# A change to a kernel

A Trainium2 kernel in Tile. Each change is traced through the code before it is run; then its result is given, and at the end why.

## The inputs

From the reference program:

~~~python
D_MODEL = 1024
BATCH = 1
SEQ = 256
DEPTH = 2
N_META = 16
MIX_WIDTH = 512
N_BRANCH = 3
N_Q_HEADS = 8
N_KV_HEADS = 2
HEAD_DIM = 64
Q_GROUP = N_Q_HEADS // N_KV_HEADS
WINDOW = 128
BLOCK = 128
ROPE_THETA = 10000.0
SSM_GROUP_SIZE = 16
SSM_GROUPS = MIX_WIDTH // SSM_GROUP_SIZE
SSM_STATE = 64
DT_MIN = 1e-3
DT_MAX = 1e-1
POOL_WINDOWS = (2, 4, 8, 16)
POOL_GROUP = MIX_WIDTH // len(POOL_WINDOWS)
D_FF = 4 * D_MODEL
EPS = 1e-6
NEG_INF = -1e30
Q_W = N_Q_HEADS * HEAD_DIM
KV_W = N_KV_HEADS * HEAD_DIM
OFF_Q = 0
OFF_K = OFF_Q + Q_W
OFF_V = OFF_K + KV_W
OFF_SSM = OFF_V + KV_W
OFF_POOL = OFF_SSM + MIX_WIDTH
OFF_GATE = OFF_POOL + MIX_WIDTH
D_IN = OFF_GATE + N_BRANCH * D_MODEL
kernel_name = "hybrid_gated_swa_s5_pool_encoder"
~~~

The reference program's inputs, by name, type and shape:

~~~text
x: float32 [1, 256, 1024]
meta_tokens: float32 [16, 1024]
norm_mix: float32 [2, 1024]
w_in: float32 [2, 1024, 4864]
attn_sink: float32 [2, 8]
ssm_lam_re: float32 [2, 2, 32, 64]
ssm_lam_im: float32 [2, 2, 32, 64]
ssm_log_dt: float32 [2, 2, 32]
ssm_b_re: float32 [2, 2, 32, 64, 16]
ssm_b_im: float32 [2, 2, 32, 64, 16]
ssm_c_re: float32 [2, 2, 32, 16, 64]
ssm_c_im: float32 [2, 2, 32, 16, 64]
ssm_d: float32 [2, 512]
ssm_glu_w: float32 [2, 512, 512]
ssm_glu_b: float32 [2, 512]
pool_w: float32 [2, 4, 128, 128]
pool_scale: float32 [2, 512]
w_branch: float32 [2, 3, 512, 1024]
w_out: float32 [2, 1024, 1024]
norm_mlp: float32 [2, 1024]
w_up: float32 [2, 1024, 4096]
w_down: float32 [2, 4096, 1024]
norm_final: float32 [1024]
~~~

## The kernel

This version passes the check below. Parts that the changes do not touch are left out, as marked.

~~~python
import math
from contextlib import ExitStack
import numpy as np
import concourse.bass as bass
import concourse.tile as tile
from concourse import mybir
from concourse._compat import with_exitstack
F32 = mybir.dt.float32
F32R = mybir.dt.float32r
I32 = mybir.dt.int32
AF = mybir.ActivationFunctionType
ALU = mybir.AluOpType
PSUM = bass.MemoryType.PSUM
DRAM = bass.MemoryType.DRAM
P = 128
D = 1024
KT = 8
NT = 272
NM = 16
DEPTH = 2
G = 32
LG = DEPTH * G
T = 4
C = NT // T
HC = C // 2
EPS = 1e-6
MAGIC = 12582912.0
# ... lines 28 to 33 left out
BOOST = 10.0
STEPS = 0
CAP = 1.0
FLAG = 16
LAGT = 1
# ... lines 39 to 42 left out
LAGP = 3
# ... lines 44 to 47 left out
SLAG = 1
ULAG = 3
LAGH = 2
TAIL = 3
AHEAD = 3
SPLIT = 2
WARM = 5
TB = 5
WINDOWS = (2, 4, 8, 16)
TWO_PI = 6.283185
EXP_C = (0.0013814601844534258, 0.008368715218959944, 0.04166838788830009, 0.1666652064534539,
         0.4999999344869878, 1.0)
SIN_C = (-0.00019517298882327887, 0.008332178145231697, -0.16666654943681816)
COS_C = (2.4438451419793905e-05, -0.0013887367514012659, 0.04166664686640138, -0.5)
C_ID, C_ONE, C_J, C_EDGE, C_MASK, C_MMETA = 0, 128, 256, 291, 355, 899
C_W = 1171
B_B, B_C, B_M, B_COS, B_SIN, B_RHO = 0, 1024, 2304, 2560, 2840, 3120
B_W = 3392
def _r(ap):
    return ap.bitcast(F32R)
@with_exitstack
def encoder(ctx: ExitStack, tc: tile.TileContext, a: dict, out: bass.AP):
    nc = tc.nc
    V, S, PO, SY = nc.vector, nc.scalar, nc.gpsimd, nc.sync
    late = []
    class TE:
        @staticmethod
        def matmul(*args, **kw):
            i = nc.tensor.matmul(*args, **kw)
            return tc.keep_in_program_order(i) if late else i
        @staticmethod
        def transpose(*args, **kw):
            i = nc.tensor.transpose(*args, **kw)
            return tc.keep_in_program_order(i) if late else i
    cp = ctx.enter_context(tc.tile_pool(name="cp", bufs=1))
    wp = ctx.enter_context(tc.tile_pool(name="wp", bufs=1))
    sp = ctx.enter_context(tc.tile_pool(name="sp", bufs=1))
    pm = ctx.enter_context(tc.tile_pool(name="pm", bufs=1, space=PSUM))
    dp = ctx.enter_context(tc.tile_pool(name="dp", bufs=1, space=DRAM))
    h = cp.tile([P, KT, NT], F32, name="h")
    xh = cp.tile([P, KT, NT], F32, name="xh")
    xl = cp.tile([P, KT, NT], F32, name="xl")
    consts = cp.tile([P, C_W], F32, name="consts")
    vecs = cp.tile([P, 76], F32, name="vecs")
    ident = consts[:, C_ID : C_ID + P]
    ones = consts[:, C_ONE : C_ONE + P]
    jtab = consts[:, C_J : C_J + HC + 1]
    def gain(n, k):
        return vecs[:, n * KT + k : n * KT + k + 1]
    def glu_b(l, m):
        return vecs[:, 40 + 4 * l + m : 41 + 4 * l + m]
    def pscale(l, m):
        return vecs[:, 48 + 4 * l + m : 49 + 4 * l + m]
    def slots(i, name):
        return cp.tile([P, 8, NT], F32, tag=f"slots{i}", name=name, bufs=1)
    ys = {}
    def ybuf(b, t):
        return ys[b][:, t, :], ys[b][:, 4 + t, :]
    def mm_tile(name):
        return pm.tile([P, 512], F32, tag="mm", name=name, bufs=3)
    def aux_tile(name):
        return pm.tile([P, 512], F32, tag="aux", name=name, bufs=2)
    def tmp(name):
        return sp.tile([P, NT], F32, tag="tmp", name=name, bufs=TB)
# ... lines 112 to 114 left out
    def plan(ap, split=True):
        chunks.append((ap, split))
        return len(chunks) - 1
    WHOLE = {(0, 0), (0, 2)}
    raws = []
    def need(i, pinned=False):
        for j in range(len(raws), min(i + AHEAD + 1, len(chunks))):
            raws.append(wp.tile([P, 8, P], F32, tag="raw", name=f"raw{j}", bufs=3))
            SY.dma_start(raws[j][:, : chunks[j][0].shape[1], :], chunks[j][0])
        for j in range(len(made), min(i + SPLIT + 1, len(chunks))):
            hi, lo = None, raws[j]
            if chunks[j][1]:
                hi = wp.tile([P, 8, P], F32, tag="hi", name=f"hi{j}", bufs=3)
                lo = wp.tile([P, 8, P], F32, tag="lo", name=f"lo{j}", bufs=3)
# ... lines 129 to 137 left out
    def whole(i):
        need(i)
        return made[i]
    def first_need(k):
        need(k - SPLIT, pinned=True)
    def product(ps, ws, xs, start=True, stop=True):
        n = len(ws)
        for i, ((wh, wl), (xa, xb)) in enumerate(zip(ws, xs)):
            TE.matmul(ps, _r(wh), _r(xa), start=start and i == 0, stop=False)
            TE.matmul(ps, _r(wh), _r(xb), start=False, stop=False)
            TE.matmul(ps, _r(wl), _r(xa), start=False, stop=stop and i == n - 1)
    ORDER = ((0, 1, 2, 3), (2, 3, 0, 1))
    plans = {}
    for l in range(DEPTH):
        plans[l, "in"] = [plan(a["w_in"][l, m]) for m in (*ORDER[l], *range(4, 11))]
        plans[l, "pool"] = plan(a["pool_w"][l], split=False)
# ... lines 154 to 184 left out
        def __init__(self, gen, rate, first=False):
            self.gen, self.rate, self.wait, self.credit = gen, rate, 0, 0.0
            side.insert(0 if first else len(side), self)
        def step(self):
            late.append(1)
            try:
                cost, self.wait = next(self.gen)
                self.credit -= cost
            except StopIteration:
                side.remove(self)
            late.pop()
        def run(self, rate):
            self.wait -= 1
            self.credit = min(self.credit + rate, max(rate, CAP))
            while self in side and self.wait <= 0 and self.credit > 0:
                self.step()
        def finish(self):
            while self in side:
                self.step()
    def pump(boost=0.0):
        for e in list(side):
            e.run(boost or e.rate)
    def first_pumps(after):
        with tc.issue_after(after):
            for _ in range(STEPS):
                pump()
    ssq = cp.tile([P, NT], F32, name="ssq")
    def squares(k, t0):
        hk = h[:, k, t0:]
        if k == 0:
            S.activation(ssq[:, t0:], hk, AF.Square)
        else:
            sq = tmp(f"sq{k}")
            S.activation(sq[:, t0:], hk, AF.Square)
            if k == KT - 1:
                return sq
            V.tensor_add(ssq[:, t0:], ssq[:, t0:], sq[:, t0:])
    def feed(n, k, t0):
        hk = h[:, k, t0:]
        S.activation(_r(xh[:, k, t0:]), hk, AF.Copy, scale=gain(n, k))
        V.scalar_tensor_tensor(
            _r(xl[:, k, t0:]), hk, gain(n, k), xh[:, k, t0:], ALU.mult, ALU.subtract
        )
        return squares(k, t0)
    eps = cp.tile([P, 1], F32, name="eps")
    PO.memset(eps, EPS)
    S.activation(ssq[:, 0:1], eps, AF.Abs_reciprocal_sqrt)
    def stats(name, t0, parts=None):
        parts = parts or [ssq]
        ps = aux_tile(f"ss_{name}")[:, t0:NT]
        for i, p_ in enumerate(parts):
            TE.matmul(ps, ones, p_[:, t0:], start=i == 0, stop=i == len(parts) - 1)
        y = sp.tile([P, NT], F32, tag="rstd", name=f"rstd_{name}", bufs=2)
        x, t = tmp(f"nx_{name}")[:, t0:], tmp(f"nt_{name}")[:, t0:]
        yy = y[:, t0:]
        S.activation(yy, ps, AF.Abs_reciprocal_sqrt, scale=1.0 / D, bias=eps)
# ... lines 241 to 247 left out
        return y, ia.ins, iv.ins
    par = {}
    space = []
    def st(n=1):
        k = next(k for k, (_, o) in enumerate(space) if o + n * G <= _.shape[1])
        t_, o = space[k]
        space[k] = (t_, o + n * G)
        t_ = t_[:, o : o + n * G]
        return t_ if n == 1 else t_.rearrange("p (n g) -> p n g", n=n)
# ... lines 257 to 269 left out
        V.tensor_tensor(k, k, k1, ALU.subtract)
        for q in (k1, k):
            V.tensor_scalar(q, q, 127.0, 8388608.0, ALU.add, ALU.mult)
            V.tensor_copy(e.bitcast(I32), q)
            V.tensor_tensor(p, p, e, ALU.mult)
        return p
    def twice(c, s, co, so, w):
        V.scalar_tensor_tensor(so, s, 2.0, c, ALU.mult, ALU.mult)
        V.scalar_tensor_tensor(w, s, -2.0, s, ALU.mult, ALU.mult)
        V.tensor_scalar(co, w, 1.0, None, ALU.add)
    lams = {}
    def params_load(l, eng):
        if l == 0:
            space[:] = [(slots(3, "scratch").rearrange("p s n -> p (s n)"), 0)]
        else:
            space[:] = [
                (sp.tile([P, 1024], F32, tag=f"b{i}", name=f"scratch{i}", bufs=1), 0) for i in (1, 2)
            ]
        lams[l] = st(3)
        eng.dma_start(lams[l], a["lam"][l])
    def ssm_params(l):
        if l not in lams:
            params_load(l, SY)
        lam = lams[l]
        lr, li = lam[:, 0], lam[:, 1]
        m5 = st(5)
        mt = m5[:, 1:]
        if not par:
            par.update(
                f4=cp.tile([P, G], F32, name="f4"),
                f=cp.tile([P, 2, G], F32, name="f"),
                f2=cp.tile([P, 2, 8, 2, 4], F32, name="f2"),
                gt=cp.tile([P, 2, 4, 4, 2, 8], F32, name="gt"),
                bz=cp.tile([P, 2, 8, 48], F32, name="bz"),
                ub=cp.tile([P, 2, 4, 2, C], F32, name="ub"),
                rhos=cp.tile([P, DEPTH, G], F32, name="rhos"),
            )
            PO.memset(par["bz"], 0.0)
            PO.memset(par["ub"], 0.0)
        f4, f, f2, gt = par["f4"], par["f"], par["f2"], par["gt"]
        rho = par["rhos"][:, l]
        dt = exp_acc(lam[:, 2])
        yield 3.0, 0
        x, th = st(), st()
        V.tensor_tensor(x, lr, dt, ALU.mult)
        V.tensor_tensor(th, li, dt, ALU.mult)
        mag = exp_acc(x)
        V.tensor_copy(mt[:, 2], mag)
        V.tensor_tensor(mt[:, 1], mag, mag, ALU.mult)
        V.tensor_tensor(mt[:, 0], mt[:, 1], mag, ALU.mult)
        V.memset(mt[:, 3], 1.0)
        V.tensor_tensor(m5[:, 0], mt[:, 1], mt[:, 1], ALU.mult)
        S.activation(rho, m5[:, 0], AF.Copy)
        yield 3.0, 0
        k, z, s_, c_, w = st(), st(), st(), st(), st()
        V.tensor_scalar(k, th, 1.0 / (2 * math.pi), MAGIC, ALU.mult, ALU.add)
        V.tensor_scalar(k, k, -MAGIC, None, ALU.add)
        c1 = 6.28125
        c2 = float(np.round((2 * math.pi - c1) * 2**22) / 2**22)
        for c in (c1, c2, 2 * math.pi - c1 - c2):
            V.scalar_tensor_tensor(th, k, -c, th, ALU.mult, ALU.add)
        V.tensor_scalar(f4, th, 4.0 / (2 * math.pi), None, ALU.mult)
        V.tensor_scalar(k, f4, MAGIC, -MAGIC, ALU.add, ALU.add)
        V.tensor_tensor(f4, f4, k, ALU.subtract)
        V.tensor_scalar(th, th, 0.25, None, ALU.mult)
        V.tensor_tensor(z, th, th, ALU.mult)
        V.tensor_scalar(s_, z, SIN_C[0], None, ALU.mult)
        for d in SIN_C[1:]:
            V.scalar_tensor_tensor(s_, s_, d, z, ALU.add, ALU.mult)
        V.scalar_tensor_tensor(s_, s_, 1.0, th, ALU.add, ALU.mult)
        V.tensor_scalar(c_, z, COS_C[0], None, ALU.mult)
# ... lines 341 to 343 left out
        yield 3.0, 0
        ct, sn = st(4), st(4)
        s2, c2_ = st(), st()
        twice(c_, s_, c2_, s2, w)
        twice(c2_, s2, ct[:, 0], sn[:, 0], w)
        twice(ct[:, 0], sn[:, 0], ct[:, 1], sn[:, 1], w)
        twice(ct[:, 1], sn[:, 1], ct[:, 3], sn[:, 3], w)
        V.tensor_tensor(ct[:, 2], ct[:, 1], ct[:, 0], ALU.mult)
        V.tensor_tensor(w, sn[:, 1], sn[:, 0], ALU.mult)
        V.tensor_tensor(ct[:, 2], ct[:, 2], w, ALU.subtract)
        V.tensor_tensor(sn[:, 2], sn[:, 1], ct[:, 0], ALU.mult)
        V.tensor_tensor(w, ct[:, 1], sn[:, 0], ALU.mult)
        V.tensor_tensor(sn[:, 2], sn[:, 2], w, ALU.add)
        yield 2.0, 0
        ar, ai, den = st(), st(), st()
        V.tensor_tensor(ar, mag, ct[:, 0], ALU.mult)
        V.tensor_scalar(ar, ar, -1.0, None, ALU.add)
        V.tensor_tensor(ai, mag, sn[:, 0], ALU.mult)
# ... lines 362 to 373 left out
        ffd = dp.tile([P, 2, P], F32, name=f"ffd{l}")
        ff = st(8).rearrange("p (c s) g -> p c s g", c=2)
        us = [st(8).rearrange("p (c s) g -> p c s g", c=2) for _ in range(2)]
        for x, tr, fx in ((us[0], ct, f), (us[1], sn, f[:, ::-1])):
            V.tensor_tensor(
                x, tr.unsqueeze(1).to_broadcast([P, 2, 4, G]), fx.unsqueeze(2).to_broadcast([P, 2, 4, G]), ALU.mult
            )
        for ri in range(2):
# ... lines 382 to 392 left out
        yield 2.0, FLAG
        ps = aux_tile(f"fft{l}")
        fs = temp(f"fs{l}")[:, : 2 * P]
        for ri in range(2):
            TE.transpose(
                ps[:, ri * P : (ri + 1) * P], ff[:, ri].rearrange("p s g -> p (s g)"), ident
            )
        S.activation(fs, ps[:, : 2 * P], AF.Copy)
        S.dma_start(ffd.rearrange("p c n -> p (c n)"), fs)
        par["ffd", l] = ffd
        yield 0.2, 0
        for lo in (0, 64):
            r_ = slice(lo, lo + 64)
            for ri, tr in ((0, ct), (1, sn)):
                o = gt[r_, ri] if lo == 0 else gt[r_, ri, ::-1]
                i0, i1 = (x[r_].rearrange("p e (q g) -> p e q g", q=4) for x in (m5[:, 3::-1], tr))
                V.tensor_tensor(o[:, :, :, 0], i0, i1, ALU.mult)
        for ri, sg in ((0, -1.0), (1, 1.0)):
            S.activation(gt[:, ri, :, :, 1], gt[:, ri, :, :, 0], AF.Copy, scale=sg)
        yield 1.0, 0
    def temp(name):
        return sp.tile([P, 2 * NT], F32, tag="te", name=name, bufs=3)
    prepared = {}
    def prepare(l, q, bun):
        g0 = 8 * q
        nm = f"{l}_{q}"
        f2, bz, gt = par["f2"], par["bz"], par["gt"]
        b1 = sp.tile([P, 1024], F32, tag="b1", name=f"b1{nm}", bufs=1)
        b2 = sp.tile([P, 1024], F32, tag="b2", name=f"b2{nm}", bufs=1)
        cc = sp.tile([P, 384], F32, tag="cc", name=f"cc{nm}", bufs=1)
        bc = sp.tile([P, 256], F32, tag="bc", name=f"bc{nm}", bufs=1)
        fd = par["ffd", l].rearrange("(s q b r) c n -> q b s (r c n)", s=T, q=4, b=2)
        SY.dma_start(cc, a["c_col"][l, q])
        SY.dma_start(bc, a["b_col"][l, q])
        for b in range(2):
            r_ = slice(64 * b, 64 * b + 64)
            SY.dma_start(b1[r_], a["b_row"][l, q, b].unsqueeze(1).to_broadcast([16, T, 1024]))
        for b in range(2):
            r_ = slice(64 * b, 64 * b + 64)
            SY.dma_start(b2[r_], fd[q, b].unsqueeze(0).to_broadcast([16, T, 1024]))
        ang, rr = temp(f"an{nm}")[:, :280], temp(f"rr{nm}")[:, :280]
        av = ang.rearrange("p (g j) -> p g j", g=8)
        f4 = par["f4"][:, g0 : g0 + 8].unsqueeze(2).to_broadcast([P, 8, HC + 1])
        V.tensor_tensor(av, f4, jtab.unsqueeze(1).to_broadcast([P, 8, HC + 1]), ALU.mult)
        V.tensor_scalar(rr, ang, MAGIC, -MAGIC, ALU.add, ALU.add)
        V.tensor_tensor(ang, ang, rr, ALU.subtract)
        S.activation(bun[:, B_SIN : B_SIN + 280], ang, AF.Sin, scale=TWO_PI)
        S.activation(rr, ang, AF.Sin, scale=TWO_PI / 2)
        S.activation(rr, rr, AF.Square)
        S.activation(bun[:, B_COS : B_COS + 280], rr, AF.Copy, scale=-2.0, bias=1.0)
        rho = bun[:, B_RHO : B_RHO + 272].rearrange("p (g j) -> p g j", g=8)
        rh = par["rhos"][:, l, g0 : g0 + 8].unsqueeze(2).to_broadcast([P, 8, HC])
        S.activation(rho, rh, AF.Copy)
        PO.memset(rho[:, :, 0], 0.0)
        yield 1.0, 0
        cv = cc.rearrange("p (x n) -> p x n", n=16)
        cs = bun[:, B_C : B_C + 1280].rearrange("p (c g m) -> p c g m", c=2, g=8)
        cg = bun[:, B_C : B_C + 1280].rearrange("p (x e n) -> p x e n", x=16, e=5)
        S.activation(cg[:, 0:8, 0], cv[:, 0:8], AF.Copy)
        S.activation(cg[:, 8:, 0], cv[:, 8:16], AF.Copy, scale=-1.0)
        ge = [
            gt[:, x, :, q].rearrange("p e c g -> p (c g) e").unsqueeze(3).to_broadcast([P, 16, 4, 16])
            for x in range(2)
        ]
        ce = [cv[:, 8 * x : 8 * x + 16].unsqueeze(2).to_broadcast([P, 16, 4, 16]) for x in range(2)]
        te = bun[:, B_B : B_B + 1024].rearrange("p (x e n) -> p x e n", x=16, e=4)
        o = cg[:, :, 1:]
        V.tensor_tensor(o, ce[0], ge[0], ALU.mult)
        yield 1.2, 0
        V.tensor_tensor(te, ce[1], ge[1], ALU.mult)
        V.tensor_tensor(o, o, te, ALU.subtract)
        yield 2.4, 0
        b1v, b2v = (x.rearrange("p (r c n) -> p r c n", r=4, c=2) for x in (b1, b2))
        bm = bun[:, B_B : B_B + 1024].rearrange("p (r c n) -> p r c n", r=4, c=2)
        bv = bc.rearrange("p (h x n) -> p h x n", h=2, x=8)
        dd = sp.tile([16, 8, 16], F32, tag="dd", name=f"dd{nm}", bufs=1)
        V.tensor_tensor(
            dd, dvec[:, l * G + g0 : l * G + g0 + 8].unsqueeze(2).to_broadcast([16, 8, 16]),
            ident[0:16, 0:16].unsqueeze(1).to_broadcast([16, 8, 16]), ALU.mult,
        )
        td = dp.tile([16, 8, 7, 16], F32, name=f"td{nm}")
        for hb in range(2):
            gs = slice(4 * hb, 4 * hb + 4)
            tq = temp(f"tq{nm}{hb}")
            V.tensor_tensor(
                tq[:, :256].rearrange("p (x y n) -> p x y n", x=2, y=8),
                bv[:, hb].unsqueeze(1).to_broadcast([P, 2, 8, 16]),
                f2[:, :, 2 * q + hb].rearrange("p x c g -> p x (c g)").unsqueeze(3).to_broadcast([P, 2, 8, 16]),
                ALU.mult,
            )
            tv = tq[:, :256].rearrange("p (x c g n) -> p x c g n", x=2, c=2, g=4)
            bt = tq[:, 256:384].rearrange("p (c g n) -> p c g n", c=2, g=4)
            V.tensor_tensor(bt, tv[:, 0], tv[:, 1, ::-1], ALU.add)
            S.activation(bz[0:64, :, gs, 0:16], bt[0:64], AF.Copy)
            S.activation(bz[64:, :, gs, 32:48], bt[64:], AF.Copy)
            c = hb
            te = temp(f"tm{nm}{c}")[:, :512]
            tv = te.rearrange("p (r n) -> p r n", r=4)
            o = bm[:, :, c]
            V.tensor_tensor(o, b1v[:, :, c], b2v[:, :, 0], ALU.mult)
            V.tensor_tensor(tv, b1v[:, :, 1 - c], b2v[:, :, 1], ALU.mult)
            V.tensor_tensor(o, o, tv, ALU.add if c else ALU.subtract)
            yield 2.7, LAGT if hb else 0
        ps = aux_tile(f"tp{nm}")
        for gl in range(4):
            for c in range(2):
                for hb in range(2):
                    g = 4 * hb + gl
                    TE.matmul(
                        ps[64 * hb : 64 * hb + 48, gl * 80 : gl * 80 + 80], bz[:, c, g, :], cs[:, c, g, :],
                        start=c == 0, stop=c == 1,
                    )
        pv = ps[:, :320].rearrange("p (g e n) -> p g e n", g=4, e=5)
        for hb in range(2):
            gs = slice(4 * hb, 4 * hb + 4)
            fw, bw = pv[64 * hb : 64 * hb + 16], pv[64 * hb + 32 : 64 * hb + 48]
            tz = temp(f"td{nm}{hb}")[0:16, :448].rearrange("p (g e n) -> p g e n", g=4, e=7)
            S.activation(tz[:, :, 3:7], fw[:, :, 0:4], AF.Copy)
            S.activation(tz[:, :, 0:3], bw[:, :, 2:5], AF.Copy)
            V.tensor_tensor(dd[:, gs], bw[:, :, 0], dd[:, gs], ALU.add)
            V.tensor_tensor(tz[:, :, 3], tz[:, :, 3], dd[:, gs], ALU.add)
            SY.dma_start(td[:, gs], tz)
        yield 0.5, 0
        mv = bun[:, B_M : B_M + 256].rearrange("(b q s) (r n) -> b s q r n", b=2, s=T, r=4)
        tw = td.rearrange("q (r b) e n -> b q r (e n)", b=2)
        for b in range(2):
            for s in range(T):
                SY.dma_start(mv[b, s], tw[b, :, :, 16 * s : 16 * s + 64])
        prepared[l, q] = True
        yield 0.1, 0
    def bundle(name):
        return sp.tile([P, B_W], F32, tag="bun", name=name, bufs=2)
    bund = dp.tile([2, P, B_W], F32, name="bund")
    dvec = cp.tile([16, LG], F32, name="dvec")
    SY.dma_start(dvec, a["d_vec"])
    PIECES = ((0, B_C), (B_C, B_M), (B_M, B_W))
    buns = {}
    def prep(l):
        yield from ssm_params(l)
        for q in range(4):
            while l == 0 and q >= 2 and q - 2 not in scanned:
                yield 0.0, 1
            bun = bundle(f"b{l}{q}")
            yield from prepare(l, q, bun)
            if l == 0 or q >= 2:
                buns[l, q] = bun
            else:
                for o, e in PIECES:
                    SY.dma_start(bund[q, :, o:e], bun[:, o:e])
    zt = cp.tile([P, 4, NT], F32, name="zt")
    udram = {}
    scanned = set()
    def scan_quarter(l, q):
        nm = f"{l}_{q}"
        while (l, q) not in udram or (l, q) not in prepared:
            yield 0.0, 1
        if (l, q) in buns:
            bun = buns[l, q]
        else:
            bun = bundle(f"b{l}{q}s")
            for o, e in PIECES:
                SY.dma_start(bun[:, o:e], bund[q, :, o:e])
        u = par["ub"][:, q % 2]
        uv = udram[l, q].rearrange("(b r q) (s c) -> b (q s) r c", r=4, b=2, s=T)
        for b in range(2):
            SY.dma_start(u[64 * b : 64 * b + 64, :, b], uv[b])
        yield 0.0, ULAG
        bm = bun[:, B_B : B_B + 1024].rearrange("p (r c n) -> p r c n", r=4, c=2)
        cs = bun[:, B_C : B_C + 1280].rearrange("p (c g m) -> p c g m", c=2, g=8)
        mv = bun[:, B_M : B_M + 256].rearrange("p (r n) -> p r n", r=4)
        cosv = bun[:, B_COS : B_COS + 280].rearrange("p (g j) -> p g j", g=8)
        sinv = bun[:, B_SIN : B_SIN + 280].rearrange("p (g j) -> p g j", g=8)
        rho = bun[:, B_RHO : B_RHO + 272]
        x = sp.tile([P, 1088], F32, tag="sx", name=f"x{nm}", bufs=1)
        z = sp.tile([P, 1096], F32, tag="sz", name=f"z{nm}", bufs=1)
        xv = x.rearrange("p (t g j) -> p t g j", t=4, g=8)
        zv = z.rearrange("p (t m) -> p t m", t=4)
        runs = (slice(0, 4, 3), slice(1, 3))
        def tab(v, gs, t):
            n = len(range(gs.start, gs.stop, gs.step or 1))
            return v[:, gs, :HC].unsqueeze(1).to_broadcast([P, t, n, HC])
        for hb in range(2):
            ps = pm.tile([P, 1024], F32, tag="ll", name=f"l{nm}{hb}", bufs=1)
            for rl in range(2):
                r = 2 * hb + rl
                for c in range(2):
                    for d in range(2):
                        for b in range(2):
                            r_ = slice(64 * b, 64 * b + 64)
                            ub = u[r_, r, b].rearrange("p (s j) -> p s j", s=2)
                            ub = (ub[:, :, ::-1] if d else ub[:, ::-1]) if c else (ub[:, ::-1, ::-1] if d else ub)
                            o = 512 * b + 4 * HC * rl + C * c
                            TE.matmul(
                                ps[64 * d : 64 * d + 64, o : o + C], bm[r_, r, c, 64 * d : 64 * d + 64], ub,
                                start=True, stop=True,
                            )
            gs = slice(4 * hb, 4 * hb + 4)
            o = xv[:, :, gs]
            tv = temp(f"tl{nm}{hb}").rearrange("p (t g j) -> p t g j", t=4, g=4)
            for b in range(2):
                lv = ps[:, 512 * b : 512 * b + 8 * HC].rearrange("p (r t j) -> p t r j", r=2, t=4)
                cb, sb_ = (tab(x, slice(4 * hb + b, 4 * hb + 4, 2), 4) for x in (cosv, sinv))
                V.tensor_tensor(o[:, :, b::2], lv, cb, ALU.mult)
                V.tensor_tensor(tv[:, :, b::2], lv[:, ::-1], sb_, ALU.mult)
            V.tensor_tensor(o[:, 0:2], o[:, 0:2], tv[:, 0:2], ALU.add)
            V.tensor_tensor(o[:, 2:4], o[:, 2:4], tv[:, 2:4], ALU.subtract)
            yield 2.1, (LAGL0, LAGL1)[l] if hb == 0 else 0
        sm = sp.tile([P, 4, 16], F32, tag="sm", name=f"sm{nm}", bufs=1)
        ze, e1, e2, s34 = (sm[:, i].rearrange("p (c g) -> p c g", c=2) for i in range(4))
        n = 8 * HC
        for k in range(2):
# ... lines 604 to 610 left out
            if k == 0:
# ... lines 612 to 614 left out
                V.memset(heads, 0.0)
                c34 = cosv[:, :, HC].unsqueeze(1).to_broadcast([P, 2, 8])
                s34t = sinv[:, :, HC].unsqueeze(1).to_broadcast([P, 2, 8])
                V.tensor_tensor(e1, ze, c34, ALU.mult)
                V.tensor_tensor(e2, ze, s34t, ALU.mult)
                V.tensor_tensor(s34[:, 0], e1[:, 0], e2[:, 1], ALU.subtract)
                V.tensor_tensor(s34[:, 1], e1[:, 1], e2[:, 0], ALU.add)
                g0 = 8 * q
                V.tensor_tensor(
                    e1, s34, par["rhos"][:, l, g0 : g0 + 8].unsqueeze(1).to_broadcast([P, 2, 8]), ALU.mult
                )
                xf = xv[:, runs[1], :, 0]
# ... lines 627 to 633 left out
        st2 = sp.tile([P, 1088], F32, tag="st2", name=f"st2{nm}", bufs=1)
        so = st2.rearrange("p (c g m) -> p c g m", c=2, g=8)
        zc = [
            zv[:, t, 1 : 1 + n].rearrange("p s (g j) -> p s g j", g=8) for t in (slice(0, 2), slice(3, 1, -1))
        ]
        al = slice(0, 8)
        for c in range(2):
            tv = temp(f"tr{nm}{c}").rearrange("p (g s j) -> p s g j", g=8, s=2)
            V.tensor_tensor(sv[:, c], zc[c], tab(cosv, al, 2), ALU.mult)
            V.tensor_tensor(tv, zc[1 - c], tab(sinv, al, 2), ALU.mult)
# ... lines 644 to 646 left out
            yield 1.9, c * (LAGY0, LAGY1)[l]
        ps = aux_tile(f"y{nm}")
        for r in range(4):
            for i in range(3):
                for b in range(2):
                    g = 2 * r + b
                    w_, m_ = (mv[:, r], u[:, r, b]) if i == 0 else (cs[:, i - 1, g, 16:], so[:, i - 1, g])
                    TE.matmul(
                        ps[64 * b : 64 * b + 64, r * C : (r + 1) * C], w_, m_, start=i == 0, stop=i == 2
                    )
        yt = sp.tile([P, NT], F32, tag="yt", name=f"yt{nm}", bufs=1)
        S.activation(yt, ps[:, :NT], AF.Copy)
        yd = dp.tile([P, NT], F32, name=f"yd{nm}")
        SY.dma_start(yd, yt)
        yq = sp.tile([P, T, C], F32, tag="yq", name=f"yq{nm}", bufs=1)
        yv = yd.rearrange("(b t q) (r c) -> b (q r) t c", b=2, t=T, r=4)
        for b in range(2):
            SY.dma_start(yq[64 * b : 64 * b + 64], yv[b])
        S.activation(
            zt[:, q].rearrange("p (c t) -> p c t", t=T), yq.rearrange("p t c -> p c t"), AF.Gelu
# ... lines 667 to 670 left out
    def scans(l):
        scanned.clear()
        for i, q in enumerate(ORDER[l]):
            yield from scan_quarter(l, q)
            if i:
                cold.append(ORDER[l][i - 1])
    def attention(l, kr, qr, vt, waits):
# ... lines 678 to 684 left out
        for gi, (q0, w, mk) in enumerate(groups):
            yps = pm.tile([P, 512], F32, tag="yps", name=f"yps{l}{gi}", bufs=1)
            per = 2 if w == P else 1
            n, hw = 2 * per, per * P
            for tp in range(2 if w == P else 1):
                nm = f"{l}{gi}{tp}"
                sc = sp.tile([P, 4, 4], F32, tag="sc", name=f"sc{nm}", bufs=2)
                mx, nm_, su, es = (sc[:, i, :n].rearrange("p (j t) -> p j t", j=2) for i in range(4))
                if w == P:
                    snk = vecs[:, 56 + 8 * l : 64 + 8 * l].rearrange("p (j t) -> p j t", j=2)
                    snk = snk[:, :, 2 * tp : 2 * tp + 2]
                else:
                    snk = vecs[:, 72 + 2 * l : 74 + 2 * l].rearrange("p (j t) -> p j t", j=2)
                pr = {}
                for t in range(per):
                    pss = [aux_tile(f"s{nm}{j}{t}") for j in range(2)]
                    if w == P:
                        for j in range(2):
                            r_ = slice(64 * j, 64 * j + 64)
                            TE.matmul(
                                pss[j][:, :NT], qr[2 * tp + t][r_, q0 : q0 + P], kr[r_],
                                start=True, stop=True,
                            )
                    else:
                        for tt in range(4):
                            for j in range(2):
                                r_ = slice(64 * j, 64 * j + 64)
                                TE.matmul(
                                    pss[j][32 * tt : 32 * tt + 32, :NT], qr[tt][r_, 0:32], kr[r_],
                                    start=True, stop=True,
                                )
                    for j in range(2):
                        p_ = sp.tile([P, NT], F32, tag="pp", name=f"p{nm}{j}{t}", bufs=4)
                        V.tensor_tensor_reduce(
                            p_, pss[j][:, :NT], mk, 0.125, -3e38, ALU.add, ALU.max, mx[:, j, t : t + 1]
                        )
                        pr[j, t] = p_
# ... lines 722 to 737 left out
                for i in range(4):
                    if prev is not None:
                        k, pts, kn = prev
                        for j in range(2):
                            TE.matmul(
                                yps[64 * j : 64 * j + 64, tp * hw : (tp + 1) * hw],
                                vt[:kn, k, 64 * j : 64 * j + 64], pts[:kn, j * hw : (j + 1) * hw],
                                start=k == 0, stop=k == 2,
                            )
                    if i < 3:
                        k0, kn = tiles[i]
                        pst = aux_tile(f"pt{nm}{i}")
                        for (j, t), p_ in pr.items():
                            o = (j * per + t) * P
                            TE.transpose(pst[:kn, o : o + P], p_[:, k0 : k0 + kn], ident)
                        pts = sp.tile([P, 512], F32, tag="pts", name=f"pts{nm}{i}", bufs=2)
                        S.activation(pts[:kn, : n * P], pst[:kn, : n * P], AF.Copy)
# ... lines 755 to 763 left out
    def pooling(l, i, u, pw, t0):
# ... lines 765 to 767 left out
        while (1 << n_) < w:
            d1, d2 = (1, 0) if n_ == 0 else (1 << (n_ - 1), 1 << (n_ - 1))
            nlo, nhi = lo + d1, hi - d2
            nx = sp.tile([P, NT + 16], F32, tag="pl", name=f"pl{l}{i}{n_}", bufs=2)
# ... lines 772 to 784 left out
        yield 0.6 + 0.35 * n_, LAGP
        ps = aux_tile(f"pps{l}{i}")[:, : NT - t0]
        TE.matmul(ps, pw[i][1], dl[:, t0:], start=True, stop=True)
        hi_, lo_ = ybuf(0, i)
        if (l, 0) in WHOLE:
# ... lines 790 to 796 left out
    with tc.high_priority():
        params_load(0, S)
        for k in range(4):
            SY.dma_start(h[:, 2 * k : 2 * k + 2, :], a["h0"][:, 2 * k : 2 * k + 2, :])
        S.dma_start(consts[:, C_ONE : C_ONE + P], a["consts"][:, C_ONE : C_ONE + P])
        S.dma_start(vecs, a["vecs"])
        warm = slots(1, "warm")
        PO.memset(warm[:, 0], 1.0)
        ps = aux_tile("warm_ps")
# ... lines 806 to 819 left out
    def first(k):
        xn = tmp(f"xn{k}")
        pin(V.tensor_tensor(xn, h[:, k], rstd, ALU.mult))
        S.activation(_r(xh[:, k]), xn, AF.Copy, scale=gain(0, k))
        return xn
    def second(k, xn):
        pin(V.scalar_tensor_tensor(_r(xl[:, k]), xn, gain(0, k), xh[:, k], ALU.mult, ALU.subtract))
# ... lines 827 to 836 left out
    for l in range(DEPTH):
        t0 = 0 if l == 0 else NM
        N = NT - t0
# ... lines 840 to 843 left out
        def scaled(o, ps):
            if rstd is None:
                S.activation(o, ps, AF.Copy)
            else:
                r = rstd[:, NT - ps.shape[1] :] if len(ps.shape) == 2 else rstd.rearrange(
                    "p (c s) -> p s c", s=T)
                V.tensor_tensor(o, ps, r, ALU.mult)
        def proj(i, full=True, name=""):
            ps = mm_tile(f"pj{name}{l}")
            n = NT if full else N
            ws, x_ = need(i), xs if full else xc
            product(ps[:, :n], ws[:4], x_[:4], stop=False)
            pump()
            product(ps[:, :n], ws[4:], x_[4:], start=False)
            return ps[:, :n]
        def evac_u(q, ps):
            ue = tmp(f"ue{l}{q}").rearrange("p (s c) -> p s c", s=T)
            scaled(ue[:, ::-1], ps.rearrange("p (c s) -> p s c", s=T))
            ud = dp.tile([P, NT], F32, name=f"ud{l}{q}")
            S.dma_start(ud, ue.rearrange("p s c -> p (s c)"))
            udram[l, q] = ud
# ... lines 865 to 888 left out
        def rope(ps, o, c0, name):
            n = NT - c0
            xe = tmp(f"xe{name}")[:, :n]
            for p0 in range(0, P, 32):
                S.activation(xe[p0 : p0 + 32], ps[p0 ^ 32 : (p0 ^ 32) + 32], AF.Copy)
            V.tensor_tensor(o[:, c0:], ps, crs[:, c0:], ALU.mult)
            yield 0.4, 1
            V.tensor_tensor(xe, xe, srs[:, c0:], ALU.mult)
            V.tensor_tensor(o[:, c0:], o[:, c0:], xe, ALU.add)
            yield 0.7, 0
        vt = sp.tile([P, 3, P], F32, tag="vt", name=f"vt{l}", bufs=1)
        def values(ps):
            scaled(ve, ps)
            yield 0.1, 1
            vp = aux_tile(f"vp{l}")
            for i, (k0, kn) in enumerate(((0, P), (P, P), (2 * P, NM))):
                TE.transpose(vp[:kn, i * P : (i + 1) * P], ve[:, k0 : k0 + kn], ident)
            S.activation(vt[:, 0:2].rearrange("p i n -> p (i n)"), vp[:, : 2 * P], AF.Copy)
            S.activation(vt[:NM, 2], vp[:NM, 2 * P : 3 * P], AF.Copy)
            yield 0.1, 0
# ... lines 909 to 912 left out
        def urgent(gen):
            e = Side(gen, 5.0, True)
            waits.append(e)
            e.step()
            e.wait += 1
            return e
# ... lines 919 to 929 left out
        for i in range(4):
            ps = proj(plans[l, "in"][10 + i], name=f"p{i}")
            pw = pw or need(plans[l, "pool"])
            u = sp.tile([P, NT + 16], F32, tag="pu", name=f"pu{l}{i}", bufs=2)
# ... lines 934 to 940 left out
        def gate(b, m):
            ps = proj(plans[l, "g", b][m], full=False, name=f"g{b}{m}")
            g = gates[:, m, t0:]
            if rstd is None:
                S.activation(g, ps, AF.Tanh, scale=0.5)
            else:
                V.tensor_tensor(g, ps, rstd[:, t0:], ALU.mult)
                S.activation(g, g, AF.Tanh, scale=0.5)
            pump()
# ... lines 950 to 977 left out
        def split_z(q):
            S.activation(_r(zs[:, q, t0:]), zt[:, q, t0:], AF.Copy)
            V.tensor_sub(_r(zs[:, 4 + q, t0:]), zt[:, q, t0:], zs[:, q, t0:])
# ... lines 981 to 998 left out
        for m2 in range(2):
            gw = need(plans[l, "glu"][m2])
            for i in range(2):
                m = 2 * m2 + i
                ps = mm_tile(f"gl{l}{m}")[:, :N]
                product(ps, [gw[4 * i + q] for q in ORDER[l]], zx)
                tb = tmp(f"gt{l}{m}")[:, t0:]
                hb = sp.tile([P, 1], F32, tag="hb", name=f"hb{l}{m}", bufs=2)
                S.activation(hb, glu_b(l, m), AF.Copy, scale=0.5)
                S.activation(tb, ps, AF.Tanh, scale=0.5, bias=hb)
                V.scalar_tensor_tensor(tb, tb, 1.0, zt[:, m, t0:], ALU.add, ALU.mult)
                hi, lo = ybuf(2, m)
# ... lines 1011 to 1026 left out
        for m in range(8):
# ... lines 1028 to 1030 left out
            sq7 = feed(2 * l + 1, m, t0)
        if l == DEPTH - 1:
            break
        rq = sp.tile([P, NT], F32, tag="rq", name=f"rq{l}", bufs=1)
# ... lines 1035 to 1078 left out
    H = P
# ... lines 1080 to 1082 left out
    gf = slots(4, "gf").rearrange("p s n -> p (s n)")[:, :D]
    SY.dma_start(gf, a["gfin"].to_broadcast([P, D]))
    two = pm.tile([P, 1024], F32, tag="ll", name="acc0", bufs=1)
    accs = [
        [two[:, :512], two[:, 512:]],
        [pm.tile([P, 512], F32, tag="yps", name="acc1", bufs=1), aux_tile("acc2")],
    ]
    def tok(x, b):
        return x[:, NM + H * b : NM + H * b + H]
    def small(name):
        return sp.tile([P, 2], F32, tag="sml", name=name, bufs=12)
    def rsqrt(name, x):
        w = x.shape[1]
        m_, y, t, z = (small(f"{name}{i}")[:, :w] for i in range(4))
        S.activation(y, x, AF.Abs_reciprocal_sqrt, scale=1.0 / D, bias=eps)
        V.tensor_scalar(m_, x, 1.0 / D, EPS, ALU.mult, ALU.add)
        V.tensor_tensor(t, y, y, ALU.mult)
        V.scalar_tensor_tensor(t, t, -0.5, m_, ALU.mult, ALU.mult)
        V.scalar_tensor_tensor(z, t, 1.5, y, ALU.add, ALU.mult)
        return z
    def turned(g):
        b, c = g // 2, g % 2
        ps = mm_tile(f"hT{g}")
        for i in range(4):
            TE.transpose(ps[:, i * P : (i + 1) * P], tok(h[:, 4 * c + i], b), ident)
        S.activation(hT[:, b, 512 * c : 512 * c + 512], ps, AF.Copy)
    stream = iter(plans["mlp"])
    hid = []
    def up(m):
        ps = mm_tile(f"up1{m}")[:, :N]
        product(ps, need(next(stream)), xc)
        re, sq = tmp(f"re1{m}")[:, t0:], tmp(f"rs1{m}")[:, t0:]
        hi, lo = (r[:, m % 8, t0:] for r in ring)
        S.activation(re, ps, AF.Relu)
        S.activation(sq, re, AF.Square)
        S.activation(_r(hi), re, AF.Square)
        V.tensor_tensor(_r(lo), sq, hi, ALU.subtract)
        hid.append(tuple(r[:, m % 8] for r in ring))
    def down(m, ws, b, c):
        (wh, wl), (hi, lo) = ws, hid[m]
        o = accs[b][c]
        for i, (x, w) in enumerate(((hi, wh), (lo, wh), (hi, wl))):
            TE.matmul(
                o, _r(tok(x, b)), _r(w[:, 4 * c : 4 * c + 4].rearrange("p m n -> p (m n)")),
                start=m == 0 and i == 0, stop=m == 31 and i == 2,
            )
    for m in range(LAGH):
        up(m)
    ps = aux_tile("sst")
    for b in range(2):
        for i, p_ in enumerate((ssq, sq7)):
            TE.matmul(ps[:, b : b + 1], tok(p_, b), ones[:, 0:1], start=i == 0, stop=i == 1)
    rm = rsqrt("rm", ps[:, 0:2])
    rq = small("rq")
# ... lines 1137 to 1149 left out
    for b in range(2):
        for c in range(2):
            for e in held[32 - TAIL :]:
                down(*e, b, c)
            cs = slice(512 * c, 512 * c + 512)
            r = res[:, b, cs]
            V.scalar_tensor_tensor(r, accs[b][c], rq[:, b : b + 1], hT[:, b, cs], ALU.mult, ALU.add)
            S.activation(hT[:, b, cs], r, AF.Square, accum_out=st[b][:, c : c + 1])
            if c == 0:
                V.tensor_tensor(hT[:, b, cs], r, gf[:, cs], ALU.mult)
        ss = small(f"ss{b}")
        V.tensor_tensor(ss[:, 0:1], st[b][:, 0:1], st[b][:, 1:2], ALU.add)
# ... lines 1162 to 1164 left out
        V.scalar_tensor_tensor(res[:, b, 512:], res[:, b, 512:], rf, gf[:, 512:], ALU.mult, ALU.mult)
        SY.dma_start(out[H * b : H * b + H, 512:], res[:, b, 512:])
def _tables():
    c = np.zeros((P, C_W), np.float32)
    i = np.arange(P)
    c[:, C_ID : C_ID + P] = np.eye(P)
    c[:, C_ONE : C_ONE + P] = 1.0
    inv = np.float32(10000.0) ** (-np.arange(32, dtype=np.float32) * np.float32(2.0) / np.float32(64.0))
    ang = (np.arange(NT, dtype=np.float32)[None, :] * inv[i % 32][:, None]).astype(np.float32)
    sgn = np.where(i % 64 < 32, -1.0, 1.0)[:, None]
    rope = np.stack([np.cos(ang.astype(np.float64)), sgn * np.sin(ang.astype(np.float64))], axis=1)
    key = np.arange(NT - NM)
    for b in range(2):
# ... lines 1178 to 1182 left out
    for k, w in enumerate(WINDOWS):
        tok = np.concatenate([np.arange(8), np.arange(NT - 8, NT)])
        cnt = np.clip(tok + w // 2, 0, NT) - np.clip(tok - w // 2, 0, NT)
        c[:, C_EDGE + 16 * k : C_EDGE + 16 * k + 16] = (1.0 / cnt.astype(np.float32)).astype(np.float32)
    j = np.arange(HC)
    c[:, C_J : C_J + HC] = j
    c[:, C_J + HC] = HC
    return c, rope.astype(np.float32)
def _pack(w):
    k, m = w.shape
    return w.reshape(k // P, P, m // P, P).transpose(2, 1, 0, 3)
def _layout(i):
    f = {k: np.asarray(v) for k, v in i.items()}
    L = DEPTH
    o = dict(zip(("consts", "rope"), _tables()))
    h0 = np.concatenate([f["meta_tokens"], f["x"][0]], axis=0)
    o["h0"] = h0.T.reshape(KT, P, NT).transpose(1, 0, 2)
    heads = np.concatenate([np.r_[64 * t : 64 * t + 64, 64 * (t + 4) : 64 * (t + 4) + 64] for t in range(4)])
    g = np.arange(512).reshape(4, 4, 2, 16)
    feed = g.transpose(0, 2, 1, 3).reshape(-1)
    chan = g.transpose(0, 2, 3, 1).reshape(-1)
    g0 = 1792
    cols = np.concatenate([
        768 + feed, 512 + np.arange(128), 640 + np.arange(128), heads,
        1280 + np.arange(512), g0 + 2048 + np.arange(1024), g0 + np.arange(1024), g0 + 1024 + np.arange(1024)])
    o["w_in"] = np.stack([_pack(f["w_in"][l][:, cols]) for l in range(L)])
    wb = []
    for l in range(L):
        w = f["w_branch"][l]
        per = []
        for b in (w[2], w[0][heads], w[1][chan]):
            p = _pack(b)
            per.append(p.reshape(4, 2, P, 4, P).transpose(0, 2, 1, 3, 4).reshape(4, P, 8, P))
        wb.append(np.stack(per))
    o["w_br"] = np.stack(wb)
    o["w_out"] = np.stack([_pack(f["w_out"][l]) for l in range(L)])
    o["w_up"] = np.stack([_pack(f["w_up"][l]) for l in range(L)])
    o["w_dn"] = np.stack([
        _pack(f["w_down"][l]).reshape(8, P, 4, 8, P).transpose(0, 2, 1, 3, 4) for l in range(L - 1)])
    o["w_dt"] = f["w_down"][L - 1].reshape(32, P, 8, P)
    o["gfin"] = f["norm_final"].reshape(1, D)
    o["glu_w"] = np.stack([
        _pack(f["ssm_glu_w"][l][chan][:, chan]).reshape(2, 2, P, 4, P).transpose(0, 2, 1, 3, 4).reshape(2, P, 8, P)
        for l in range(L)])
    o["pool_w"] = f["pool_w"].transpose(0, 2, 1, 3)
    v = []
    for n in (f["norm_mix"][0], f["norm_mlp"][0], f["norm_mix"][1], f["norm_mlp"][1], f["norm_final"]):
        v.append(n.reshape(KT, P).T)
    for n in (f["ssm_glu_b"][:, chan], f["pool_scale"]):
        v += [n[l].reshape(4, P).T for l in range(L)]
    v += [np.broadcast_to(f["attn_sink"][l][None], (P, 8)) for l in range(L)]
    v += [np.repeat(f["attn_sink"][l].reshape(2, 4), 32, axis=1).T for l in range(L)]
    o["vecs"] = np.concatenate(v, axis=1)
    ld = np.broadcast_to(f["ssm_log_dt"][..., None], f["ssm_lam_re"].shape)
    lam = np.stack([f["ssm_lam_re"], f["ssm_lam_im"], ld])
    o["lam"] = lam.transpose(1, 2, 4, 0, 3).reshape(L, P, 3, G)
    b = np.stack([f["ssm_b_re"], f["ssm_b_im"]])
    b = b.reshape(2, L, 2, 4, 4, 2, 64, 16)
    o["b_row"] = b.transpose(1, 3, 5, 7, 4, 0, 2, 6).reshape(L, 4, 2, 16, 1024)
    bc = b.reshape(2, L, 2, 4, 2, 4, 64, 16)
    o["b_col"] = bc.transpose(1, 3, 2, 6, 4, 0, 5, 7).reshape(L, 4, P, 256)
    c = np.stack([f["ssm_c_re"], f["ssm_c_im"], f["ssm_c_re"]])
    c = c.reshape(3, L, 2, 4, 8, 16, 64)
    o["c_col"] = c.transpose(1, 3, 2, 6, 0, 4, 5).reshape(L, 4, P, 384)
    o["d_vec"] = f["ssm_d"].reshape(L, G, 16).transpose(2, 0, 1).reshape(16, LG)
    return {k: np.ascontiguousarray(x, dtype=x.dtype) for k, x in o.items()}
def build(arrays):
    import concourse.bacc as _bacc
    nc = _bacc.Bacc("TRN2", target_bir_lowering=False, num_devices=1)
    args = {}
    for name, x in arrays.items():
        args[name] = nc.dram_tensor(
            f"in_{name}_dram", x.shape, mybir.dt.from_np(x.dtype), kind="ExternalInput"
        ).ap()
    out = nc.dram_tensor("out_0_dram", (NT - NM, D), F32, kind="ExternalOutput").ap()
    with tile.TileContext(nc) as tc:
        encoder(tc, args, out)
    return nc
def kernel(**inputs):
    from concourse.bass_utils import run_bass_kernel_spmd as _run
    arrays = _layout(inputs)
    nc = build(arrays)
    r = _run(nc, [{f"in_{k}_dram": x for k, x in arrays.items()}], core_ids=[0])
    got = r.results[0]["out_0_dram"]
    return np.ascontiguousarray(got.reshape(1, NT - NM, D))
~~~

## The check

Each version is built for the chip and then run in the instruction-level simulator with its race detector on. The run must end, and the outputs must be finite and agree with the reference within bounds. A version can fail by a data race, a semaphore race, a deadlock, NaN or inf, wrong values, a read of memory that it has not written, or a refusal by the build. The simulator fills memory that was never written with NaN and refuses most reads of bytes that still belong to an earlier tile. Tile gives a tile its slot at its first write; tiles of one tag take their slots in the order in which the code first writes them, while other ready work may be reordered; a deadlock over slots is found when the kernel is built.

## Change 1, to the kernel above

~~~diff
--- before.py
+++ after.py
@@ -300,11 +300,10 @@
                 f=cp.tile([P, 2, G], F32, name="f"),
                 f2=cp.tile([P, 2, 8, 2, 4], F32, name="f2"),
                 gt=cp.tile([P, 2, 4, 4, 2, 8], F32, name="gt"),
-                bz=cp.tile([P, 2, 8, 48], F32, name="bz"),
+                bz=cp.tile([P, 2, 8, 16], F32, name="bz"),
                 ub=cp.tile([P, 2, 4, 2, C], F32, name="ub"),
                 rhos=cp.tile([P, DEPTH, G], F32, name="rhos"),
             )
-            PO.memset(par["bz"], 0.0)
             PO.memset(par["ub"], 0.0)
         f4, f, f2, gt = par["f4"], par["f"], par["f2"], par["gt"]
         rho = par["rhos"][:, l]
@@ -465,12 +464,12 @@
         b1v, b2v = (x.rearrange("p (r c n) -> p r c n", r=4, c=2) for x in (b1, b2))
         bm = bun[:, B_B : B_B + 1024].rearrange("p (r c n) -> p r c n", r=4, c=2)
         bv = bc.rearrange("p (h x n) -> p h x n", h=2, x=8)
-        dd = sp.tile([16, 8, 16], F32, tag="dd", name=f"dd{nm}", bufs=1)
+        dd = sp.tile([P, 2, 16], F32, tag="dd", name=f"dd{nm}", bufs=1)
         V.tensor_tensor(
-            dd, dvec[:, l * G + g0 : l * G + g0 + 8].unsqueeze(2).to_broadcast([16, 8, 16]),
-            ident[0:16, 0:16].unsqueeze(1).to_broadcast([16, 8, 16]), ALU.mult,
+            dd, dvec[:, l, q].unsqueeze(2).to_broadcast([P, 2, 16]),
+            eye.unsqueeze(1).to_broadcast([P, 2, 16]), ALU.mult,
         )
-        td = dp.tile([16, 8, 7, 16], F32, name=f"td{nm}")
+        td = dp.tile([P, 2, 7, 16], F32, name=f"td{nm}")
         for hb in range(2):
             gs = slice(4 * hb, 4 * hb + 4)
             tq = temp(f"tq{nm}{hb}")
@@ -483,8 +482,7 @@
             tv = tq[:, :256].rearrange("p (x c g n) -> p x c g n", x=2, c=2, g=4)
             bt = tq[:, 256:384].rearrange("p (c g n) -> p c g n", c=2, g=4)
             V.tensor_tensor(bt, tv[:, 0], tv[:, 1, ::-1], ALU.add)
-            S.activation(bz[0:64, :, gs, 0:16], bt[0:64], AF.Copy)
-            S.activation(bz[64:, :, gs, 32:48], bt[64:], AF.Copy)
+            S.activation(bz[:, :, gs], bt, AF.Copy)
             c = hb
             te = temp(f"tm{nm}{c}")[:, :512]
             tv = te.rearrange("p (r n) -> p r n", r=4)
@@ -493,38 +491,40 @@
             V.tensor_tensor(tv, b1v[:, :, 1 - c], b2v[:, :, 1], ALU.mult)
             V.tensor_tensor(o, o, tv, ALU.add if c else ALU.subtract)
             yield 2.7, LAGT if hb else 0
-        ps = aux_tile(f"tp{nm}")
-        for gl in range(4):
+        pss = [aux_tile(f"tp{nm}{d}") for d in range(2)]
+        for rd in range(2):
             for c in range(2):
-                for hb in range(2):
-                    g = 4 * hb + gl
-                    TE.matmul(
-                        ps[64 * hb : 64 * hb + 48, gl * 80 : gl * 80 + 80], bz[:, c, g, :], cs[:, c, g, :],
-                        start=c == 0, stop=c == 1,
-                    )
-        pv = ps[:, :320].rearrange("p (g e n) -> p g e n", g=4, e=5)
-        for hb in range(2):
-            gs = slice(4 * hb, 4 * hb + 4)
-            fw, bw = pv[64 * hb : 64 * hb + 16], pv[64 * hb + 32 : 64 * hb + 48]
-            tz = temp(f"td{nm}{hb}")[0:16, :448].rearrange("p (g e n) -> p g e n", g=4, e=7)
-            S.activation(tz[:, :, 3:7], fw[:, :, 0:4], AF.Copy)
-            S.activation(tz[:, :, 0:3], bw[:, :, 2:5], AF.Copy)
-            V.tensor_tensor(dd[:, gs], bw[:, :, 0], dd[:, gs], ALU.add)
-            V.tensor_tensor(tz[:, :, 3], tz[:, :, 3], dd[:, gs], ALU.add)
-            SY.dma_start(td[:, gs], tz)
+                for ct in range(4):
+                    g = 4 * rd + ct
+                    for d in range(2):
+                        r_ = slice(64 * d, 64 * d + 64)
+                        TE.matmul(
+                            pss[d][32 * ct : 32 * ct + 16, rd * 80 : rd * 80 + 80], bz[r_, c, g], cs[r_, c, g],
+                            start=c == 0, stop=c == 1,
+                        )
+        fw, bw = (x[:, :160].rearrange("p (r e n) -> p r e n", r=2, e=5) for x in pss)
+        tz = temp(f"td{nm}")[:, :224].rearrange("p (r e n) -> p r e n", r=2, e=7)
+        V.tensor_tensor(dd, bw[:, :, 0], dd, ALU.add)
+        S.activation(tz[:, :, 3:7], fw[:, :, 0:4], AF.Copy)
+        S.activation(tz[:, :, 0:3], bw[:, :, 2:5], AF.Copy)
+        V.tensor_tensor(tz[:, :, 3], tz[:, :, 3], dd, ALU.add)
+        SY.dma_start(td, tz)
         yield 0.5, 0
-        mv = bun[:, B_M : B_M + 256].rearrange("(b q s) (r n) -> b s q r n", b=2, s=T, r=4)
-        tw = td.rearrange("q (r b) e n -> b q r (e n)", b=2)
+        mv = bun[:, B_M : B_M + 256].rearrange("(b s q) (x y n) -> b s q x y n", b=2, s=T, x=2, y=2)
+        tw = td.rearrange("(y b q) x e n -> b q x y (e n)", y=2, b=2)
         for b in range(2):
             for s in range(T):
-                SY.dma_start(mv[b, s], tw[b, :, :, 16 * s : 16 * s + 64])
+                for y in range(2):
+                    SY.dma_start(mv[b, s, :, :, y], tw[b, 0:16, :, y, 16 * s : 16 * s + 64])
         prepared[l, q] = True
         yield 0.1, 0
     def bundle(name):
         return sp.tile([P, B_W], F32, tag="bun", name=name, bufs=2)
     bund = dp.tile([2, P, B_W], F32, name="bund")
-    dvec = cp.tile([16, LG], F32, name="dvec")
+    dvec = cp.tile([P, DEPTH, 4, 2], F32, name="dvec")
+    eye = cp.tile([P, 16], F32, name="eye")
     SY.dma_start(dvec, a["d_vec"])
+    SY.dma_start(eye, a["eye"])
     PIECES = ((0, B_C), (B_C, B_M), (B_M, B_W))
     buns = {}
     def prep(l):
@@ -1244,7 +1244,9 @@
     c = np.stack([f["ssm_c_re"], f["ssm_c_im"], f["ssm_c_re"]])
     c = c.reshape(3, L, 2, 4, 8, 16, 64)
     o["c_col"] = c.transpose(1, 3, 2, 6, 0, 4, 5).reshape(L, 4, P, 384)
-    o["d_vec"] = f["ssm_d"].reshape(L, G, 16).transpose(2, 0, 1).reshape(16, LG)
+    d = f["ssm_d"].reshape(L, 4, 2, 4, 16).transpose(3, 4, 0, 1, 2)
+    o["d_vec"] = np.concatenate([d, 0 * d], axis=1).reshape(P, L, 4, 2)
+    o["eye"] = np.tile(np.eye(32, 16, dtype=np.float32), (4, 1))
     return {k: np.ascontiguousarray(x, dtype=x.dtype) for k, x in o.items()}
 def build(arrays):
     import concourse.bacc as _bacc
~~~

### Trace

1. The hunks in order.
- `par["bz"]` shrinks from `[P, 2, 8, 48]` to `[P, 2, 8, 16]` and loses `PO.memset(par["bz"], 0.0)`.
- `dd` goes from `[16, 8, 16]` to `[P, 2, 16]`, built from `dvec[:, l, q]` and a new `eye`. DRAM tile `td` becomes `[P, 2, 7, 16]`.
- The two activations into `bz` become one, `S.activation(bz[:, :, gs], bt, AF.Copy)`.
- One `aux` tile becomes two, `pss[0]` and `pss[1]`. The matmuls now use 64 contraction rows and write 16 partitions at `32 * ct`. Evacuation covers all 128 partitions, with one `tz` and one store.
- `mv` and `tw` get new rearrangements, with 16 DMAs instead of 8.
- `dvec` becomes `[P, DEPTH, 4, 2]`, `eye` is `[P, 16]`, and both are loaded on SY.
- The host builds a new `d_vec` and `eye`.

2. Does the lost memset leave part of `bz` unwritten? For hb=0, `gs` is 0:4; for hb=1, it is 4:8. `bt` is `[P, 2, 4, 16]` and the destination is `[P, 2, 4, 16]`. After both trips all of 2×8×16 is written on 128 partitions, before the matmuls that follow in the generator. The memset existed for the padding columns 16:32 and the other half's columns, which no longer exist. Closed.

3. Are the new host arrays the right shape? `f["ssm_d"].reshape(L, 4, 2, 4, 16).transpose(3, 4, 0, 1, 2)` is (ct, q16, L, quarter, rd). Concatenating zeros on axis 1 gives (4, 32, L, 4, 2), reshaped to (128, 2, 4, 2), which matches `dvec`. `np.tile(np.eye(32, 16), (4, 1))` is (128, 16), which matches `eye`. For partition 32·ct+p with p below 16, `dd` holds d at column p; for p from 16 to 31 both factors are zero. Both are SBUF operands starting at partition 0 and fully loaded by SY. Legal and defined.

4. The matmul loop by hand.
- First trip, rd=0, c=0, ct=0: g=0, d=0 reads `bz[0:64, 0, 0]` (64×16) and `cs[0:64, 0, 0]` (64×80), writing `pss[0][0:16, 0:80]` with start. d=1 uses rows 64:128 and writes `pss[1][0:16, 0:80]`.
- Middle trip, rd=0, c=1, ct=2: g=2, writes `pss[d][64:80, 0:80]`, accumulating.
- Last, rd=1, c=1, ct=3, d=1: g=7, writes `pss[1][96:112, 80:160]`, stop.

Each output stays inside a bank.

5. Could an opening matmul destroy a sum still open? The Trainium skill's PSUM page says `first_mm` clears the bits of a whole bank for the quadrants written. Within one rd, the four ct values own four different quadrants. The rd=1 start at quadrant ct comes after the rd=0, c=1 matmul of that quadrant. Only completed sums lose bits, and their data stays. Closed.

6. Do two row tiles write one bank together? d=0 uses rows 0:64 and only `pss[0]`; d=1 uses rows 64:128 and only `pss[1]`. They are two live `aux` tiles, hence two banks. Closed by `pss[d]`. As for slots, `aux` has `bufs=2`, and the generator does not yield between first write and last read, so no other `aux` tile is written between them. No slot cycle follows.

7. Are all partitions read from the two tiles written? Among the readers are:
`fw, bw = (x[:, :160].rearrange(...) for x in pss)`
`V.tensor_tensor(dd, bw[:, :, 0], dd, ALU.add)`
`S.activation(tz[:, :, 3:7], fw[:, :, 0:4], AF.Copy)`
The reads cover partitions 0 to 127. The writes cover `32 * ct : 32 * ct + 16`, that is 0–15, 32–47, 64–79 and 96–111. Partitions 16–31, 48–63, 80–95 and 112–127 of columns 0:160 have no writer under these tiles.

8. Could the matmul itself fill the rest of the 32-partition quadrant? The stationary operand has 16 columns. The skill's PSUM page states that on the inactive partitions of a written quadrant the bit is set and the data is untouched. So partitions 16–31 keep what the slot held. `aux` slots were used before, for example by `warm_ps` and `fft0`; the transposes into `fft{l}` write columns 0:256 on all 128 partitions. The bytes therefore belong to an earlier tile, or were never written.

9. Does it help that the padding is discarded later? `tw[b, 0:16, :, y, ...]` takes only the first 16 of each 32 rows of `td`, so junk would not reach `bun`. The read itself still happens, in the first `V.tensor_tensor` and both activations. The removed code read `pv[64 * hb : 64 * hb + 16]` and `+ 32 : + 48`, inside its 48 written rows. The zero rows in `d_vec` and `eye` define `dd`, not `bw`. Under the stated check this read is refused at the first `prepare(0, 0)`.

10. The stores and loads after it. `tz` is `[P, 2, 7, 16]`: e 3:7 from `fw`, 0:3 from `bw`, so complete, and `td` is stored whole. With g = 4x+2y+b, r = 2x+y, so `(x y n)` and `(y b q)` agree on r and b. For b=0, s=0, y=0 the destination is `[16, 2, 64]` and the source `[16, 2, 64]`. Shapes match, and all 256 columns on all 128 partitions get covered.

11. Does the partition order match the consumer? The old view was `"(b q s) (r n) -> b s q r n"`, partition 64b+4q+s. The new one is `"(b s q) ..."`, partition 64b+16s+q. In `scan_quarter`, `u` is loaded through `rearrange("(b r q) (s c) -> b (q s) r c")`, partition 4q+s, and that line is unchanged. The matmul with `mv[:, r]` against `u[:, r, b]` contracts partition with partition. At partition 1, `u` holds q=0, s=1 while `mv` now holds s=0, q=1. `b1[r_]`, loaded as `[16, T, 1024]`, also keeps q outer. The local term is therefore permuted, giving finite wrong values if the run got that far.

12. Weighing. Slots, banks, accumulation bits, shapes and host arrays hold. Two faults remain, each independent of schedule: the evacuation reads half of each PSUM quadrant without a writer, and the `mv` partition order disagrees with `u`. The first occurs in `prepare`, before any scan uses `mv`, and stops the run there. The forecast is a read of unwritten or stale PSUM bytes; wrong values would follow behind it.

Verdict before the run: it reads memory that it has not written, or goes out of bounds (chance of passing: 3 in 100).

### Result

The version read memory that it had not written, or went out of bounds.

~~~text
RuntimeError: Attempt to read data for psum tensor tp0_00_910 (id: 25) accessed memory that's potentially conflicting with
  - pps00_874 (line 109, id: 23)
~~~

## Trying a fix

Steps 7 and 8 found it: `tp0_00` is `pss[0]` of `prepare(0, 0)`, and the full-height read reaches unwritten partitions, where `pps00`'s bytes remain. Zero-padding `bz` to 32 columns writes each quadrant whole and keeps the joint evacuation. Step 11's partition order is mended too.

~~~diff
--- before.py
+++ after.py
@@ -301,8 +301,9 @@
                 f2=cp.tile([P, 2, 8, 2, 4], F32, name="f2"),
                 gt=cp.tile([P, 2, 4, 4, 2, 8], F32, name="gt"),
-                bz=cp.tile([P, 2, 8, 16], F32, name="bz"),
+                bz=cp.tile([P, 2, 8, 32], F32, name="bz"),
                 ub=cp.tile([P, 2, 4, 2, C], F32, name="ub"),
                 rhos=cp.tile([P, DEPTH, G], F32, name="rhos"),
             )
+            PO.memset(par["bz"], 0.0)
             PO.memset(par["ub"], 0.0)
         f4, f, f2, gt = par["f4"], par["f"], par["f2"], par["gt"]
@@ -483,5 +484,5 @@
             bt = tq[:, 256:384].rearrange("p (c g n) -> p c g n", c=2, g=4)
             V.tensor_tensor(bt, tv[:, 0], tv[:, 1, ::-1], ALU.add)
-            S.activation(bz[:, :, gs], bt, AF.Copy)
+            S.activation(bz[:, :, gs, 0:16], bt, AF.Copy)
             c = hb
             te = temp(f"tm{nm}{c}")[:, :512]
@@ -500,5 +501,5 @@
                         r_ = slice(64 * d, 64 * d + 64)
                         TE.matmul(
-                            pss[d][32 * ct : 32 * ct + 16, rd * 80 : rd * 80 + 80], bz[r_, c, g], cs[r_, c, g],
+                            pss[d][32 * ct : 32 * ct + 32, rd * 80 : rd * 80 + 80], bz[r_, c, g], cs[r_, c, g],
                             start=c == 0, stop=c == 1,
                         )
@@ -511,5 +512,5 @@
         SY.dma_start(td, tz)
         yield 0.5, 0
-        mv = bun[:, B_M : B_M + 256].rearrange("(b s q) (x y n) -> b s q x y n", b=2, s=T, x=2, y=2)
+        mv = bun[:, B_M : B_M + 256].rearrange("(b q s) (x y n) -> b s q x y n", b=2, s=T, x=2, y=2)
         tw = td.rearrange("(y b q) x e n -> b q x y (e n)", y=2, b=2)
         for b in range(2):
~~~

Four outputs of 32 rows cover all 128 partitions of columns 0:160 in both tiles; the padding rows are zero, and the loads into `mv` skip them. `bz` is written whole: memset, then columns 0:16. At 512 floats per partition it stays below the original 768. `mv` again meets `u` at partition 64b+4q+s. Aux slots and first writes are unchanged. The remaining risk is a layout slip that the early stop hid. Chance of passing: 90 in 100.

The patched version passed the check.

The pass confirms that the five edits together close the refused read and give right values; the patched version was not run on a chip. It is a cure: each matmul now writes the 32 rows of its strip. The row halves, the joint evacuation and the single store stay. It gives up the 16-column `bz` and the dropped memset. No run tested the `mv` line alone, so its part is not proven.

## Why change 1 failed

The rule that decides the case is the check's: most reads of bytes that still belong to an earlier tile are refused, the evacuation's reads here among them. It holds for rows that are discarded afterwards too. Before the change, the evacuation read only 16-row bands inside the 48 rows that each matmul wrote.

For this read alone, only the checker objects. The Trainium skill's PSUM page says inactive partitions keep their data, and the junk rows pass through lane-wise operations and are dropped by `tw[b, 0:16, ...]`. No run on a chip tested this.

The trace in hindsight. Steps 7, 8 and 9 decided it, and they hold. Step 8 left open whose bytes lay there, naming `warm_ps` and `fft0` as examples and also allowing never-written memory; for `pss[0]` the message names a pooling tile, `pps00`. Step 11's second fault stands in the printed code, but the run stopped before it, so its wrong values were not seen. The patched version does not have it, since its view is `"(b q s) (x y n) -> b s q x y n"`. No deciding step rested on left-out lines.

To carry over. When a change alters which bytes of a tile are written or read, as when matmul outputs are repacked into strips and the evacuation is merged into one full-partition read, compare the bytes written with those read, even for rows dropped later. Check also that a reordered partition view still matches the operand it is contracted with.
